# A change to a kernel

A Trainium2 kernel in raw Bass. Each change is traced through the code before it is run; then its result is given, and at the end why.

## The inputs

From the reference program:

~~~python
D_MODEL = 1024
BATCH = 1
SEQ = 1024
DEPTH = 1
D_MIX = D_MODEL
SB_HEAD_DIM = 64
D_SB = D_MIX // 2
SB_HEADS = D_SB // SB_HEAD_DIM
BLOCK_Q = 128
D_LRU = D_MIX // 4
LRU_BLOCKS = 4
LRU_BLOCK = D_LRU // LRU_BLOCKS
LRU_CONV_WIDTH = 4
LRU_C = 8.0
D_CONF = D_MIX // 4
CONF_CONV_WIDTH = 31
D_IN = 3 * D_SB + 2 * D_LRU + 2 * D_CONF
N_GROUPS = 4
EXPERTS_PER_GROUP = 8
N_EXPERTS = N_GROUPS * EXPERTS_PER_GROUP
TOP_K_FINE = 2
D_EXPERT = D_MODEL // 2
MOE_BLOCK = 256
EPS = 1e-6
DEPTH_2 = 2
GRID_W = 64
CTX_LEN = 256
DEEPNORM_ALPHA = (2 * DEPTH_2) ** 0.25
DEEPNORM_BETA = (8 * DEPTH_2) ** -0.25
LN_EPS = 1e-6
N_EVEN = (DEPTH_2 + 1) // 2
N_ODD = DEPTH_2 // 2
GLA_HEADS = 4
GLA_DK = 64
GLA_DV = 128
GLA_QK_W = GLA_HEADS * GLA_DK
GLA_V_W = GLA_HEADS * GLA_DV
GLA_GATE_RANK = 16
GLA_TAU = 16.0
GLA_CHUNK = 64
MLA_HEADS = 8
MLA_NOPE = 64
MLA_ROPE = 32
MLA_V = 64
MLA_Q_RANK = 256
MLA_KV_RANK = 128
MLA_V_W = MLA_HEADS * MLA_V
MLA_SCALE = (MLA_NOPE + MLA_ROPE) ** -0.5
def setup_inputs(seed=0):
    out = dict(first_inputs(seed))
    for name, value in second_inputs(seed + 1).items():
        if name != "x":
            out[name + "_2"] = value
    return out
def setup_inputs(seed=0):
    import zlib
    import numpy as np
    out = dict(_drawn_inputs(seed))
    spreads = {}
    factors = {'k_norm_g': 2.785,
     'lru_ba': 8.0,
     'lru_bx': 6.201,
     'conf_ln_b': 4.255,
     'conf_pw_b': 2.903,
     'ctx_2': 8.0,
     'c_ctx_2': 4.153,
     'ada_b_2': 5.148,
     'gla_b_2': 8.0,
     'gla_norm_g_2': 8.0,
     'mla_q_norm_g_2': 8.0,
     'mla_w_uq_2': 6.905,
     'mla_kv_norm_g_2': 8.0,
     'sgu_b_2': 4.841}
    for name, (base, spread) in spreads.items():
        noise = np.random.default_rng([zlib.crc32(name.encode()), seed]).standard_normal(out[name].shape)
        drawn = base * np.exp(spread * noise) if base else spread * noise
        out[name] = jnp.asarray(drawn.astype(out[name].dtype))
    for name, factor in factors.items():
        out[name] = (out[name] * factor).astype(out[name].dtype)
    return out
~~~

## The kernel

This version passes the check below. Parts that the changes do not touch are left out, as marked.

~~~python
from contextlib import ExitStack
import concourse.bass as bass
from concourse import mybir
F32 = mybir.dt.float32
F32R = mybir.dt.float32r
I32 = mybir.dt.int32
U32 = mybir.dt.uint32
ALU = mybir.AluOpType
ACT = mybir.ActivationFunctionType
AX = mybir.AxisListType.X
ADD, SUB, MUL, MAX, MIN = ALU.add, ALU.subtract, ALU.mult, ALU.max, ALU.min
EPS = 1e-6
# ... lines 13 to 15 left out
        self.sem, self.step, self.n, self.count = sem, step, 0, {}
    def up(self, *key):
        self.n += self.step
        assert not Signal.settled or self.count[key] == self.n, (self.sem, key)
        self.count[key] = self.n
        return self.sem, self.step
    def at(self, *key):
        return self.sem, self.count[key] if Signal.settled else self.count.get(key, 0)
# ... lines 24 to 26 left out
    def up(self, *key):
        return self.base.up(self.stage, *key)
    def at(self, *key):
        return self.base.at(self.stage, *key)
# ... lines 31 to 42 left out
    def wait_ge(self, sem, value):
        if value > self.had.get(id(sem), 0):
            self.had[id(sem)] = value
            self.e.wait_ge(sem, value)
    def then(self, ins, sig, *key):
        ins.then_inc(*sig.up(*key))
        self.wait_ge(*sig.at(*key))
class Ring:
    def __init__(self, banks):
        self.banks, self.bank, self.before, self.empty = banks, {}, {}, {}
        self.start()
    def start(self):
        self.at, self.held = {}, {}
    def take(self, key, order):
        n = self.at.get(order, 0)
        self.at[order] = n + 1
# ... lines 59 to 61 left out
        self.before[key] = self.held.get(b)
        self.held[b] = key
        return self.banks[b]
    def ps(self, *key):
        return self.banks[self.bank[key]]
    def emptied(self, *key):
        return self.empty.get(self.before[key], [])
    def frees(self, key, *counts):
        self.empty[key] = list(counts)
# ... lines 71 to 73 left out
T = 1024
NT = 8
D = 1024
CAP = 128
NEXP = 32
NOV = 15
NBLK = NEXP + NOV
K4 = 256
DFT_SCALE = float((T * 128.0) ** -0.5)
def constants():
# ... lines 84 to 87 left out
    parts = {
        "ident": s == t, "ones": s + t >= 0, "bd64": same, "sltu": s < t, "glaf": same & (s <= t), "glar": same & (s >= t),
    }
    ang = np.arange(128) * 2.0 * np.pi / 128
    c2 = np.arange(128)[:, None] * np.arange(128)[None, :] % 128
    parts["perm"] = (s // 32 == t // 32) & (s % 32 == (t + 16) % 32)
# ... lines 94 to 100 stand in the diff
    n = np.arange(T)
    a = np.concatenate([(n // 64).astype(np.float32)[:, None] * inv, (n % 64).astype(np.float32)[:, None] * inv], 1)
    a = a.astype(np.float32)
    cos, sin = np.cos(a).T, np.sin(a).T
    rope_c = np.tile(np.concatenate([cos, cos]), (4, 1))
# ... lines 106 to 112 left out
    return {
        "k_small": np.ascontiguousarray(np.concatenate(flat, 1)),
        "k_rope": np.stack([rope_c, rope_s]).astype(np.float32),
        "k_dft": cn.astype(np.float32),
    }
def build(nc, A, out):
# ... lines 119 to 125 stand in the diff
    NC = at
    ctx = ExitStack()
    with ctx:
# ... lines 129 to 135 stand in the diff
        sigs = []
        def sig(name, step=1):
            sigs.append(Signal(ctx.enter_context(nc.semaphore(name)), step))
            return sigs[-1]
        def load(name):
            return sig(name, 16)
        def mem(kb, shape, p=128):
            n = 1
            for s in shape:
                n *= s
            o = round(kb * K4)
            ap = MEM[0:p, o:o + n]
            if len(shape) == 2:
                ap = ap.rearrange("p (a b) -> p a b", a=shape[0])
            if len(shape) == 3:
                ap = ap.rearrange("p (a b c) -> p a b c", a=shape[0], b=shape[1])
            return ap
        rounds = {}
        def rounded(kb, n):
# ... lines 155 to 158 left out
        def cst(name):
            o, n = constants_at[name]
            return CS[:, o:o + n]
        small_at = [0]
# ... lines 163 to 169 stand in the diff
        def mm3(p, o, l, r, c, ls, rs, first, last):
            mm(p, o, l.hi[c][:, ls], r.hi[c][:, rs], first, False)
# ... lines 172 to 194 left out
        X = mem(0, [NT, D])
# ... lines 196 to 198 left out
        class Pieces:
            def __init__(self, name, pieces, loads):
# ... lines 201 to 203 left out
                slot = {}
# ... lines 205 to 209 left out
            def rows(self, kb, srcs, R, n):
# ... lines 211 to 231 left out
            def frees(self, i, count):
                self.free[i] = count
# ... lines 234 to 253 left out
        def piece(kb, src, col, n=256):
# ... lines 255 to 259 left out
        def proj3(p, key, w, col, src, t0, m=128, n=512):
# ... lines 261 to 275 left out
        class Turned:
# ... lines 277 to 337 left out
            def split_scalar(self, p):
                for q, c, m in self.blocks():
                    s_ = slice(512 * q, 512 * q + 128 * m)
# ... lines 341 to 356 left out
            def split_vector(self, p):
                p.wait_ge(*self.dve.at("norm", self.n // 2 * 2 - 1))
                for q, c, m in self.blocks():
                    s_ = slice(512 * q, 512 * q + 128 * m)
# ... lines 361 to 374 left out
        rows = mem(150, [256])
# ... lines 376 to 418 left out
            p.e.tensor_copy(ct, PB.ps("rows")[:, 0:94]).then_inc(*pro_dve.up("ct"))
# ... lines 420 to 448 left out
        in_pe, in_act, in_dve = sig("in_pe"), sig("in_act"), sig("in_dve")
# ... lines 450 to 694 left out
        AZ = (7,)
        def conf_tensor(p):
            for _ in range(62):
                yield
            for half in range(2):
                s0 = slice(512 * half, 512 * half + 512)
                cb = take(p, "cm", half, order=AZ)
# ... lines 702 to 707 left out
                cb = take(p, "cs", half, order=AZ)
# ... lines 709 to 715 left out
                for j in range(2):
                    cb = take(p, "cw", half, j, order=AZ)
# ... lines 718 to 792 left out
        def conf_pool(p):
            p.wait_ge(*pro_pe.at("rows"))
# ... lines 795 to 798 left out
        DV, DVD = mem(96, [NT, 512]), mem(TB, [NT, 512])
        STEP = rounded(162, 384)
        ITEMS = [(hp, qt) for hp in range(4) for qt in range(8)]
        N_AT = len(ITEMS)
        CHUNK = [(s, c) for s, (hp, qt) in enumerate(ITEMS) for c in range(1 + qt // 4)]
# ... lines 804 to 812 stand in the diff
        WL = [rounded(kb, 1024) for kb in (80, 84, 88, 92, 96, 100, 160, 164)]
# ... lines 814 to 823 stand in the diff
            p.wait_ge(*at_pe.at("t", N_AT - 1, 3))
            for i in range(NT):
                if i == 6:
                    p.wait_ge(*wo_dve.at(5))
                p.e.dma_start(X[:, i, :], xs[:, i, :]).then_inc(*x_in[i].up("again"))
        def steps_tensor(p):
            p.wait_ge(*at_act.at("step"))
# ... lines 831 to 856 left out
        def keys_tensor(p, s):
            hp, qt = ITEMS[s]
# ... lines 859 to 869 left out
        def turn_left_tensor(p, s):
            hp, qt = ITEMS[s]
# ... lines 872 to 881 left out
        def weighted_tensor(p, s):
            hp, qt = ITEMS[s]
# ... lines 884 to 890 left out
            for kb in range(2 * g + 2):
                parts = [(DV, 0, 256)] if kb < 2 * g else [(DVD, 0, 128), (DV, 128, 128)] if kb == 2 * g else [(DVD, 128, 128)]
# ... lines 893 to 898 left out
        def turn_left_copy(p, s):
            hp, qt = ITEMS[s]
# ... lines 901 to 934 left out
        def keep_scalar(p, s):
            hp, qt = ITEMS[s]
# ... lines 937 to 973 left out
        def left_vector(p, s):
            hp, qt = ITEMS[s]
            n = 128 * qt + 128
            p.wait_ge(*at_act.at("keep", CHUNK.index((s, qt // 4))))
            p.wait_ge(*at_pool.at("keep", s))
            for h in range(2):
                keep = KP[s % 3][:, h, 0:n][:, ::-1]
                p.e.tensor_tensor_scan(keep, keep, zero.broadcast_to([128, n]), 1.0, MUL, ADD).then_inc(*at_dve.up("left", s, h))
        def weighted_vector(p, s):
# ... lines 983 to 996 stand in the diff
                p.wait_ge(*at_act.at("keep", CHUNK.index((s, qt // 4))))
                p.e.affine_select(out=v, in_=v, compare_op=ALU.is_gt, fill=1.0, base=0, pattern=[[0, 2], [-1, 128]], channel_multiplier=1
                                  ).then_inc(*at_pool.up("keep", s))
# ... lines 1000 to 1067 left out
        def w_out_vector(p):
# ... lines 1069 to 1071 left out
            for i in range(NT):
                p.wait_ge(*x_in[i].at("again"))
                for q in range(2):
                    s_ = slice(512 * q, 512 * q + 512)
                    p.wait_ge(*wo_pe.at(i, q))
                    p.e.tensor_tensor(X[:, i, s_], PB.ps("wo", i, q), X[:, i, s_], ADD).then_inc(*wo_dve.up("x", i, q))
# ... lines 1078 to 1081 left out
                bn_row(p, n2_dve, i, X[:, i, :])
        ada_d = nc.dram_tensor("ada_d", [2, 2, 3072], F32).ap()
# ... lines 1084 to 1090 stand in the diff
        ada_pe, ada_act, ada_pool_ = sig("ada_pe"), sig("ada_act"), sig("ada_pool")
        def ada_pool(p):
# ... lines 1093 to 1102 left out
        def ada_fetch(p, i):
            g, k = i // 4, i % 4
            if i >= 5:
                p.wait_ge(*ada_pe.at(i - 5))
            if i == 5:
                p.wait_ge(*n2_pe.at("t", 0, 7))
                p.wait_ge(*h2_out.at(3))
# ... lines 1110 to 1127 left out
        def ada_tensor(p, i0, i1):
            for i in range(i0, i1):
                g, k = i // 4, i % 4
                ps = take_bank(p, 5 + g, "ada", g) if k == 0 else PB.ps("ada", g)
                if k == 0:
                    p.wait_ge(*ada_act.at("silu"))
                    p.wait_ge(*bias_in.at())
                    for j in range(4):
                        n = 4 * g + j
                        mm(p, ps[32 * j:32 * j + 32, :], cst("ident")[0:12, n:n + 1].broadcast_to([12, 32]), BIA, True, False)
                p.wait_ge(*ada_landed(i))
                for h in range(2):
                    for j in range(4):
                        last = mm(p, ps[32 * j:32 * j + 32, :], SCP[:, 2 * k + h, :], mem(ADA_AT[i][h], [2048])[:, 512 * j:512 * j + 512],
                                  False, k == 3 and h == 1)
                last.then_inc(*ada_pe.up(i))
        def ada_rows(p, g):
            p.wait_ge(*ada_pe.at(4 * g + 3))
            p.then(p.e.activation(ARW[g], PB.ps("ada", g), ACT.Copy), ada_act, "rows", g)
            PB.frees(("ada", g), ada_act.at("rows", g))
# ... lines 1148 to 1158 stand in the diff
        FEW = (0, 1, 2, 3, 4)
        wr_in, g2_in, h2_out, h2_rest_out = load("wr_in"), load("g2_in"), load("h2_out"), load("h2_rest_out")
        n2_pe, n2_act, n2_dve = sig("n2_pe"), sig("n2_act"), sig("n2_dve")
        def norm2_sync(p):
            p.wait_ge(*wo_pe.at(7, 1))
            p.e.dma_start(WR[:, :, 0:4], A["router_coarse"][0].rearrange("(p c) g -> p c g", c=8)).then_inc(*wr_in.up("c"))
# ... lines 1165 to 1172 stand in the diff
            p.wait_ge(*n2_act.at("rs"))
            p.wait_ge(*g2_in.at())
            for q in range(2):
                for j in range(4):
                    i = 4 * q + j
                    if i == 6:
                        p.wait_ge(*ada_pe.at(1))
                    p.e.scalar_tensor_tensor(H2[i], X[:, i, :], rs8[:, i:i + 1], G2R, MUL, MUL).then_inc(*n2_dve.up("h", i))
                for c in range(1, 8, 2):
                    p.wait_ge(*n2_pe.at("t", q, c))
                    p.e.tensor_copy(H2T[:, c, 512 * q:512 * q + 512], PB.ps("h2", q, c)).then_inc(*n2_dve.up("t", q, c))
                    PB.frees(("h2", q, c), n2_dve.at("t", q, c))
# ... lines 1185 to 1192 stand in the diff
                for j in range(4):
                    i = 4 * q + j
                    p.wait_ge(*n2_dve.at("h", i))
                    p.e.dma_start(h2d[128 * i:128 * i + 128, :], H2[i]).then_inc(*(h2_rest_out if q else h2_out).up(i))
                for c in range(0, 8, 2):
                    p.wait_ge(*n2_pe.at("t", q, c))
                    p.e.activation(H2T[:, c, 512 * q:512 * q + 512], PB.ps("h2", q, c), ACT.Copy).then_inc(*n2_act.up("t", q, c))
                    PB.frees(("h2", q, c), n2_act.at("t", q, c))
            p.wait_ge(*n2_pe.at("logits"))
# ... lines 1202 to 1204 left out
        def norm2_tensor(p):
            ada_tensor(p, 0, 2)
            for q in range(2):
                for c in range(8):
                    ps = take(p, "h2", q, c, order=FEW)
                    for j in range(4):
                        p.wait_ge(*n2_dve.at("h", 4 * q + j))
                        last = p.e.transpose(ps[:, 128 * j:128 * j + 128], H2[4 * q + j][:, c::8], cst("ident"))
                    last.then_inc(*n2_pe.up("t", q, c))
# ... lines 1214 to 1216 left out
            for c in range(8):
                for q in range(2):
                    p.wait_ge(*(n2_dve if c % 2 else n2_act).at("t", q, c))
                    last = mm(p, ps[64 * q:64 * q + 36, :], WR[:, c, :], H2T[:, c, 512 * q:512 * q + 512], c == 0, c == 7)
            last.then_inc(*n2_pe.up("logits"))
            p.wait_ge(*n2_act.at("logits"))
            for i in range(NT):
                q0 = 64 * (i // 4)
                ps = PB.ps("tokens", i // 4) if i % 4 else take(p, "tokens", i // 4, order=FEW)
# ... lines 1226 to 1232 stand in the diff
            for s in shape:
                n *= s
            ap = mem(rt_at[0], list(shape))
            rt_at[0] += n / 256
            return ap
        rt_pe, rt_act, rt_dve = sig("rt_pe"), sig("rt_act"), sig("rt_dve")
# ... lines 1239 to 1243 left out
        mc, ec, oc, sc, wg_ = tmp(8), tmp(8, 4), tmp(8, 4), tmp(8), tmp(8)
        mask, pen, LM = tmp(8, 32), tmp(8, 32), tmp(8, 32)
        m1, m2, o1, o2 = tmp(8), tmp(8), tmp(8, 32), tmp(8, 32)
        G1, G2 = small(8), small(8)
        e2, s2 = tmp(8), tmp(8)
# ... lines 1249 to 1269 stand in the diff
            for q in range(2):
                last = e.tensor_copy(L[:, 4 * q:4 * q + 4, :], PB.ps("tokens", q)[:, 0:144].rearrange("p (a b) -> p a b", a=4))
# ... lines 1272 to 1275 left out
            e.tensor_tensor(ec, LC, bcast(mc, 4), SUB).then_inc(*rt_dve.up("ec"))
            p.wait_ge(*rt_act.at("ec"))
# ... lines 1278 to 1302 left out
            p.wait_ge(*rt_pe.at("tot"))
# ... lines 1304 to 1312 left out
            p.then(e.tensor_tensor(BO, BO, cst("eidx"), SUB), rt_dve, "bo")
            p.wait_ge(*rt_pe.at("pos"))
# ... lines 1315 to 1317 left out
            p.then(e.tensor_tensor(OV, OV, BO.unsqueeze(1).broadcast_to([128, 8, 32]), MUL), rt_dve, "moved")
            p.then(e.tensor_tensor(PO, PO, OV, ADD), rt_dve, "slot")
            p.then(e.tensor_tensor(PO, PO, cst("eidx").unsqueeze(1).broadcast_to([128, 8, 32]), ADD), rt_dve, "place")
# ... lines 1321 to 1343 stand in the diff
            p.wait_ge(*rt_dve.at("d2"))
            p.e.activation(e2, e2, ACT.Exp).then_inc(*rt_act.up("e2"))
            for g in range(3):
                ada_rows(p, g)
        def router_tensor(p):
# ... lines 1349 to 1352 left out
            mm(p, ps[:, 0:256], cst("ones"), PR.rearrange("p a b -> p (a b)"), False, True).then_inc(*rt_pe.up("pos"))
            ps = take(p, "tot", order=FEW)
            p.wait_ge(*rt_dve.at("tot"))
# ... lines 1356 to 1374 stand in the diff
        for e in range(NEXP):
            turns += [(e, UW), (e + 1, GW), (e, DW)]
        pieces, place = [], {}
        for e, (nm, c, n) in turns:
            if e < NEXP:
                for q in range(2):
                    r = slice(c // 2 * q, c // 2 * q + c // 2)
                    place[nm, e, q] = len(pieces)
# ... lines 1383 to 1389 stand in the diff
        HTB = [mem(56, [4, 128]), mem(58, [4, 128])]
        YBE = [mem(60, [1024]), mem(192, [1024])]
        XH = [[rounded(o + 2 * q, 512) for q in range(4)] for o in (40, 176)]
# ... lines 1393 to 1403 stand in the diff
        def gather(p, n):
# ... lines 1405 to 1424 stand in the diff
            for e in range(NEXP):
                product_tensor(p, e, 1, (lambda: turn_tensor(p, e + 1)) if e + 1 < NEXP else None)
                if e + 1 < NEXP:
# ... lines 1428 to 1431 left out
        def turn_tensor(p, n):
            k = n % 2
            p.wait_ge(*rows_in[k].at(n))
            for q in range(2):
# ... lines 1436 to 1438 left out
                last.then_inc(*moe_pe.up("x", n, q))
        def product_tensor(p, n, v, middle):
            hi, lo = cols(XH[n % 2][0:2], 4), cols(XH[n % 2][2:4], 4)
            for q in range(2):
                i = place[("exp_w_gate", "exp_w_up")[v], n, q]
                if q == 0:
                    ps = take_bank(p, 2 + v, "gu", n, v)
                    p.wait_ge(*moe_dve.at("x", n, 1))
# ... lines 1447 to 1503 left out
        def product_scalar(p, n, v, middle):
# ... lines 1505 to 1508 left out
            if v == 0:
                p.wait_ge(*moe_pe.at("gu", n, 0, 1))
                if n >= 2:
                    p.wait_ge(*moe_dve.at("hd", n - 2))
                p.e.activation(SGB[n % 2], PB.ps("gu", n, 0), ACT.Silu).then_inc(*moe_act.up("silu", n))
                PB.frees(("gu", n, 0), moe_act.at("silu", n))
        def turn_hidden_scalar(p, n):
            p.wait_ge(*moe_pe.at("h", n))
            if n >= 2:
                p.wait_ge(*moe_pe.at("y", n - 2, 1, 1))
            p.e.activation(HH[n % 2][0], PB.ps("h", n), ACT.Copy).then_inc(*moe_act.up("h", n))
        def down_scalar(p, n):
            k = n % 2
            if n >= 2:
                p.wait_ge(*y_out[k].at(n - 2))
            for o in range(2):
# ... lines 1525 to 1532 stand in the diff
            product_vector(p, 0, 0, None)
            for e in range(NEXP):
                product_vector(p, e, 1, (lambda: turn_vector(p, e + 1)) if e + 1 < NEXP else None)
                if e + 1 < NEXP:
# ... lines 1537 to 1541 left out
        def turn_vector(p, n):
            for q in range(2):
                l = XH[n % 2][2 + q]
                p.wait_ge(*moe_act.at("x", n, q))
                if n >= 2:
                    p.wait_ge(*moe_pe.at("gu", n - 2, 1, 1))
                p.e.tensor_tensor(l, PB.ps("x", n, q), XH[n % 2][q].bitcast(F32), SUB).then_inc(*moe_dve.up("x", n, q))
                PB.frees(("x", n, q), moe_dve.at("x", n, q))
        def product_vector(p, n, v, middle):
# ... lines 1551 to 1554 left out
            if v == 1:
                p.wait_ge(*moe_pe.at("gu", n, 1, 1))
                p.wait_ge(*moe_act.at("silu", n))
                if n >= 2:
                    p.wait_ge(*moe_pe.at("h", n - 2))
                p.e.tensor_tensor(HDB[n % 2], PB.ps("gu", n, 1), SGB[n % 2], MUL).then_inc(*moe_dve.up("hd", n))
                PB.frees(("gu", n, 1), moe_dve.at("hd", n))
        def turn_hidden_vector(p, n):
            h, l = HH[n % 2]
            p.wait_ge(*moe_act.at("h", n))
            if n >= 2:
                p.wait_ge(*moe_pe.at("y", n - 2, 1, 1))
            p.e.tensor_tensor(l, PB.ps("h", n), h.bitcast(F32), SUB).then_inc(*moe_dve.up("h", n))
            PB.frees(("h", n), moe_dve.at("h", n))
        ov_pe, ov_act, ov_dve = sig("ov_pe"), sig("ov_act"), sig("ov_dve")
        ov_rows = [load("ov_rows0_in"), load("ov_rows1_in")]
        ov_w = [load("ov_gate_in"), load("ov_up_in"), load("ov_down_in")]
        ov_y = [load("ov_y0_out"), load("ov_y1_out")]
        past = sig("past_overflow")
        OVW = [mem(96, [8, 512]), mem(64, [8, 512]), mem(80, [4, 1024])]
        def overflow(p, name, body):
            p.wait_ge(*rt_dve.at("ei"))
            p.wait_ge(*moe_pe.at("y", NEXP - 1, 1, 1))
# ... lines 1578 to 1584 stand in the diff
                p.wait_ge(*ov_pe.at("y", NOV - 1, 1))
                for k in range(2):
                    p.wait_ge(*ov_y[k].at(NOV - 1 - (NOV - 1 - k) % 2))
# ... lines 1588 to 1599 left out
        def overflow_pool(p):
            for b in range(NOV):
                k = b % 2
# ... lines 1603 to 1610 stand in the diff
                p.wait_ge(*ov_rows[k].at(b))
                for q in range(2):
                    if b:
                        p.wait_ge(*ov_dve.at("x", b - 1, q))
# ... lines 1615 to 1617 left out
                for v in range(2):
                    p.wait_ge(*ov_w[v].at(b))
                    p.wait_ge(*ov_dve.at("x", b, 1))
                    if b:
                        p.wait_ge(*(ov_dve.at("hd", b - 1) if v else ov_act.at("silu", b - 1)))
# ... lines 1623 to 1625 left out
                p.wait_ge(*ov_dve.at("hd", b))
                if b:
                    p.wait_ge(*ov_act.at("h", b - 1))
# ... lines 1629 to 1632 left out
                p.wait_ge(*ov_act.at("h", b))
                for q in range(2):
                    if b:
                        p.wait_ge(*(ov_act if q else ov_dve).at("y", b - 1))
# ... lines 1637 to 1639 left out
        def overflow_scalar(p):
            for b in range(NOV):
                k = b % 2
                p.wait_ge(*ov_pe.at("gu", b, 0))
                if b >= 2:
                    p.wait_ge(*ov_dve.at("hd", b - 2))
                p.e.activation(SGB[k], banks[2], ACT.Silu).then_inc(*ov_act.up("silu", b))
# ... lines 1647 to 1649 left out
                p.e.activation(HTB[k], banks[4].rearrange("p (a b) -> p a b", a=4), ACT.Copy).then_inc(*ov_act.up("h", b))
                p.wait_ge(*ov_pe.at("y", b, 1))
# ... lines 1652 to 1660 stand in the diff
                for q in range(2):
                    p.wait_ge(*ov_pe.at("x", b, q))
                    if b >= 2:
                        p.wait_ge(*ov_pe.at("gu", b - 2, 1))
                    p.e.tensor_copy(XTB[k][:, 4 * q:4 * q + 4, :], banks[q].rearrange("p (a b) -> p a b", a=4)
                                    ).then_inc(*ov_dve.up("x", b, q))
                p.wait_ge(*ov_pe.at("gu", b, 1))
                p.wait_ge(*ov_act.at("silu", b))
                if b >= 2:
                    p.wait_ge(*ov_pe.at("h", b - 2))
                p.e.tensor_tensor(HDB[k], banks[3], SGB[k], MUL).then_inc(*ov_dve.up("hd", b))
                p.wait_ge(*ov_pe.at("y", b, 0))
# ... lines 1673 to 1698 stand in the diff
                p.e.dma_start(x2d[i], X[:, i, :]).then_inc(*x2_out.up(i))
        gbc, gnc, qnc, kvc = small(4), small(1), small(2), small(1)
        cols_in, mods_in = load("cols2_in"), load("mods_in")
        SH, SCL = {}, {}
        for key in ("l0", "c0", "l1"):
# ... lines 1704 to 1721 left out
        def mods_pool(p):
# ... lines 1723 to 1728 left out
            for key, l, r in (("l0", 0, 0), ("c0", 0, 1), ("l1", 1, 0)):
                p.e.dma_start(SH[key], ada_d[l, r, 0:1024].rearrange("(p c) -> p c", c=8)).then_inc(*mods_in.up(key, 0))
# ... lines 1731 to 1736 stand in the diff
        def even_norms_vector(p):
            p.wait_ge(*mods_in.at("l1", 1))
# ... lines 1739 to 1770 left out
        for n_, key in enumerate(plain):
# ... lines 1772 to 1820 left out
        def even_tensor(p, norms):
# ... lines 1822 to 1835 left out
            none = iter(())
# ... lines 1837 to 1849 left out
        def even_elementwise(p, who, split, norms):
# ... lines 1851 to 1871 left out
            none = iter(())
# ... lines 1873 to 2465 left out
        class Post:
# ... lines 2467 to 2527 left out
            def vector(self, p):
                self.before(p)
                p.wait_ge(*self.rows_in[0].at())
                for i in range(NT):
                    p.wait_ge(*self.arrived(i))
                    for q in range(2):
                        s_ = slice(512 * q, 512 * q + 512)
# ... lines 2535 to 2778 left out
        def out_of_dft(p, g_):
# ... lines 2780 to 2784 left out
            p.e.tensor_tensor(MINUS[g_], PLUS[g_], PB.ps("dft", g_, 1), SUB).then_inc(*od_dve.up("minus", g_))
# ... lines 2786 to 2797 left out
        def out_sync(p):
            for i in range(NT):
                p.wait_ge(*post1.pool.at("x", i))
                p.e.dma_start(od[:, i, :], X[:, i, :]).then_inc(*out_done.up(i))
            p.wait_ge(*out_done.at(7))
            p.wait_ge(*x2_out.at(7))
# ... lines 2804 to 2812 stand in the diff
        def sync(e):
# ... lines 2814 to 2827 left out
        def tensor(e):
# ... lines 2829 to 2833 left out
            attention_tensor(p, conf)
# ... lines 2835 to 2840 stand in the diff
            even_norms_tensor(p)
# ... lines 2842 to 2893 left out
        def gpsimd(e):
            p = On(e)
# ... lines 2896 to 2905 stand in the diff
        Signal.settled = False
# ... lines 2907 to 2912 left out
        block = ctx.enter_context(nc.Block())
# ... lines 2914 to 2934 left out
~~~

## The check

Each version is built for the chip and then run in the instruction-level simulator with its race detector on. The run must end, and the outputs must be finite and agree with the reference within bounds. A version can fail by a data race, a semaphore race, a deadlock, NaN or inf, wrong values, a read of memory that it has not written, or a refusal by the build. The simulator fills memory that was never written with NaN and refuses most reads of bytes that still belong to an earlier tile.

## Change 1, to the kernel above

~~~diff
--- before.py
+++ after.py
@@ -94,7 +94,8 @@
     u = np.arange(256)[None, :]
     parts["step"] = 1.0 * (s == u - 1) - 1.0 * (s == u)
     parts["iota"] = t + 0.0 * s
-    parts["tok"] = s + 128.0 * np.arange(8)[None, :]
+    token = s + 128.0 * np.arange(8)[None, :]
+    parts["row"] = np.repeat(2.0 * token + 1.0, 2, axis=1) + np.arange(16)[None, :] % 2
     parts["eidx"] = 128.0 * t[:, :32] + 0.0 * s
     parts["dftc"] = np.concatenate([np.cos(ang)[c2], np.sin(ang)[c2]], 1)
     inv = np.float32(10000.0) ** (-np.arange(8, dtype=np.float32) / 8)
@@ -119,7 +120,7 @@
     constants_at = {}
     at = 0
     for name, n in (("ident", 128), ("ones", 128), ("bd64", 128),
-                    ("sltu", 128), ("glaf", 128), ("glar", 128), ("perm", 128), ("step", 256), ("iota", 128), ("tok", 8), ("eidx", 32),
+                    ("sltu", 128), ("glaf", 128), ("glar", 128), ("perm", 128), ("step", 256), ("iota", 128), ("row", 16), ("eidx", 32),
                     ("dftc", 256)):
         constants_at[name] = (at, n)
         at += n
@@ -129,7 +130,7 @@
         MEM = ctx.enter_context(nc.sbuf_tensor("mem", [128, 401 * K4 // 2], F32))
         mem_at = nc.sbuf_base - 401 * K4 * 2
         CS = ctx.enter_context(nc.sbuf_tensor("cst", [128, NC - 256], F32))
-        SM = ctx.enter_context(nc.sbuf_tensor("small", [128, 540], F32))
+        SM = ctx.enter_context(nc.sbuf_tensor("small", [128, 534], F32))
         PSM = ctx.enter_context(nc.psum_tensor("psm", [128, 8, 512], F32))
         PB = Ring([PSM[:, i, :] for i in range(8)])
         banks = PB.banks
@@ -163,7 +164,7 @@
         def small(n):
             o = small_at[0]
             small_at[0] += n
-            assert small_at[0] <= 540, small_at
+            assert small_at[0] <= 534, small_at
             return SM[:, o:o + n]
         def mm(p, o, l, r, start, stop):
             return p.e.matmul(o, l, r, start=start, stop=stop, skip_group_check=True)
@@ -804,9 +805,7 @@
         TURNS = [(s, b) for s, (hp, qt) in enumerate(ITEMS) for b in range(1 + qt // 2)]
         at_pe, at_act, at_dve, at_pool = sig("at_pe"), sig("at_act"), sig("at_dve"), sig("at_pool")
         zero = small(1)
-        zrow = mem(44, [512])
-        ysl = nc.dram_tensor("ysl", [NBLK * 128, D], F32).ap()
-        ysl_zero, wo_in = load("ysl_zero"), [load("wo0_in"), load("wo1_in")]
+        wo_in = [load("wo0_in"), load("wo1_in")]
         w_o = A["w_out"][0].rearrange("(j p) n -> p j n", p=128)
         WO = [mem(kb, [1024]) for kb in (80, 84, 88, 92, 24, 28, 160, 164)]
         WH = [rounded(kb, 1024) for kb in (112, 128, 116, 132, 120, 136, 124, 140)]
@@ -814,10 +813,6 @@
         WO_HI = {12: 0, 14: 1, 20: 2, 22: 3, 27: 4, 29: 5}
         wo_act, wo_dve, wo_pe = [Later(x, "wo") for x in (at_act, at_dve, at_pe)]
         def attention_sync(p):
-            p.wait_ge(*at_pool.at("zrow"))
-            for b in range(NEXP, NBLK):
-                p.e.dma_start(ysl[128 * b:128 * b + 128, :].rearrange("p (q n) -> p q n", q=2),
-                              zrow.unsqueeze(1).broadcast_to([128, 2, 512])).then_inc(*ysl_zero.up(b))
             p.wait_ge(*at_pe.at("last", 7))
             for j in range(8):
                 p.e.dma_start(WO[j], w_o[:, j, :]).then_inc(*wo_in[j // 4].up(j))
@@ -983,14 +978,10 @@
             hp, qt = ITEMS[s]
             g, G = qt // 2, s // 2
             p.wait_ge(*at_pe.at("pv", G))
-            if hp == 3:
-                p.wait_ge(*ysl_zero.at(NBLK - 1))
             p.e.tensor_copy(YT[:, hp, 256 * g:256 * g + 256], PB.ps("pv", G)[:, 0:256]).then_inc(*at_dve.up("y", G))
             PB.frees(("pv", G), at_dve.at("y", G))
         def attention_pool(p):
             conf_pool(p)
-            p.wait_ge(*in_pe.at("v", 7))
-            p.e.memset(zrow, 0.0).then_inc(*at_pool.up("zrow"))
             for s in range(N_AT):
                 hp, qt = ITEMS[s]
                 v = KP[s % 3][:, :, 128 * qt:128 * qt + 128]
@@ -1084,7 +1075,7 @@
         cnd = small(16)
         SCP = mem(192.5, [8, 32])
         BIA = mem(62, [512], p=12)
-        ARW = [mem(49 + 2 * g, [512]) for g in range(3)]
+        ARW = [mem(kb, [512]) for kb in (32, 51.5, 53.5)]
         ADA_AT = [(144, 152), (184.5, 104), (64, 72), (80, 88), (160, 168), (112, 120), (184.5, 176), (64, 72), (80, 88), (160, 168), (112, 120),
                   (184.5, 176)]
         cond_in, bias_in, ada_out = load("cond_in"), load("ada_bias_in"), load("ada_out")
@@ -1148,11 +1139,10 @@
             for j in range(4):
                 n = 4 * g + j
                 p.e.dma_start(ada_d[n // 6, :, 512 * (n % 6):512 * (n % 6) + 512], ARW[g][32 * j:32 * j + 2, :]).then_inc(*ada_out.up(n))
-        h2d = nc.dram_tensor("h2d", [T + 1, D], F32).ap()
-        std = nc.dram_tensor("std", [NBLK * 128, 1], I32).ap()
+        h2d = nc.dram_tensor("h2d", [T, D], F32).ap()
+        y2d = nc.dram_tensor("y2d", [2 * T, D], F32).ap()
         H2T = mem(128, [8, T])
         WR = mem(33, [8, 36])
-        zr = mem(56, [1024], p=1)
         G2R = mem(196, [1024])
         H2 = [mem(kb, [D]) for kb in (112, 116, 120, 124, 96, 100, 104, 108)]
         LT = mem(60, [512])
@@ -1165,8 +1155,6 @@
             p.e.dma_start(WR[:, :, 4:36], A["router_fine"][0].rearrange("(p c) g -> p c g", c=8)).then_inc(*wr_in.up("all"))
             p.e.dma_start(BIA, A["ada_b_2"].rearrange("l (h n) -> (l h) n", n=512)).then_inc(*bias_in.up())
         def norm2_vector(p):
-            p.wait_ge(*wo_pe.at(7, 1))
-            p.e.memset(zr, 0.0).then_inc(*n2_dve.up("zr"))
             p.wait_ge(*n2_dve.at("mv", 7))
             p.then(p.e.tensor_tensor(sq8, mvv[:, :, 0], mvv[:, :, 0], MUL), n2_dve, "sq")
             p.e.tensor_tensor(sq8, sq8, mvv[:, :, 1], ADD).then_inc(*n2_dve.up("ms"))
@@ -1185,8 +1173,6 @@
         def norm2_scalar(p):
             ada_silu(p)
             p.e.preload_act_table_set(LN_EXP)
-            p.wait_ge(*n2_dve.at("zr"))
-            p.e.dma_start(h2d[T:T + 1, :], zr).then_inc(*h2_out.up("pad"))
             p.wait_ge(*n2_dve.at("ms"))
             rsqrt(p, rs8, sq8, 1, n2_act, "rs").then_inc(*n2_act.up("rs"))
             for q in range(2):
@@ -1226,7 +1212,7 @@
                 last = p.e.transpose(ps[:, 36 * (i % 4):36 * (i % 4) + 36], LT[q0:q0 + 36, 128 * (i % 4):128 * (i % 4) + 128],
                                      cst("ident")[q0:q0 + 36, q0:q0 + 36])
             last.then_inc(*n2_pe.up("tokens"))
-            ada_tensor(p, 4, 12)
+            ada_tensor(p, 4, 9)
         rt_at = [34.5]
         def tmp(*shape):
             n = 1
@@ -1249,21 +1235,22 @@
         OO, PR, TOT = tmp(8, 32), tmp(8, 32), tmp(32)
         NV, NVI, CN, ON, BO = tmp(32), tmp(32), tmp(32), tmp(32), tmp(32)
         PO, OV, PS_ = tmp(8, 32), tmp(8, 32), tmp(8, 2)
-        POSI = small(16).bitcast(I32).rearrange("p (a b) -> p a b", a=8)
-        TOKI = small(8).bitcast(I32)
         EB, EF = tmp(15, 32), tmp(16)
         EI = small(16).bitcast(I32)
-        INI = mem(60, [128], p=NBLK).bitcast(I32)
-        STI = mem(60.5, [128], p=NBLK).bitcast(I32)
-        STF = mem(61, [128], p=NBLK)
-        TAB = small(NBLK).bitcast(I32)
-        std_init, std_set, std_in = load("std_init"), load("std_set"), load("std_in")
+        SLOT, BLK, RH, SL = tmp(16), tmp(16), mem(56, [16, NBLK]), mem(34.5, [16, 128])
+        ROW, TOK = tmp(NBLK), tmp(NBLK)
+        TABS = small(2 * NBLK).bitcast(I32)
+        TAB, TROW = TABS[:, 0:NBLK], TABS[:, NBLK:2 * NBLK]
         def onehot(p, o, i, v, n, iota, idx, *key):
             p.then(p.e.tensor_tensor(o, i, bcast(v, n), ALU.is_equal), rt_dve, "eq", *key)
             p.then(p.e.tensor_scalar(o, o, -64.0, 64.0, MUL, ADD), rt_dve, "far", *key)
             p.then(p.e.tensor_tensor(o, o, iota, ADD), rt_dve, "at", *key)
             p.then(p.e.tensor_reduce(idx, o, AX, MIN), rt_dve, "first", *key)
             p.then(p.e.tensor_tensor(o, iota, bcast(idx, n), ALU.is_equal), rt_dve, "hot", *key)
+        def whole(p, o, i, n, *key):
+            p.then(p.e.tensor_scalar(o, i, 1.0 / n, -0.5 * (n - 1) / n, MUL, ADD), rt_dve, "middle", *key)
+            p.then(p.e.tensor_scalar(o, o, 8388608.0, None, ADD), rt_dve, "rounded", *key)
+            p.then(p.e.tensor_scalar(o, o, 8388608.0, None, SUB), rt_dve, "whole", *key)
         def router_vector(p):
             e = p.e
             p.wait_ge(*n2_pe.at("tokens"))
@@ -1321,23 +1308,34 @@
             for k, o in enumerate((o1, o2)):
                 p.then(e.tensor_tensor(OV, PO, o, MUL), rt_dve, "of", k)
                 p.then(e.tensor_reduce(PS_[:, :, k], OV, AX, ADD), rt_dve, "pos", k)
-            e.tensor_copy(POSI, PS_).then_inc(*rt_dve.up("posi"))
-            e.tensor_copy(TOKI, cst("tok")).then_inc(*rt_dve.up("toki"))
+            place_ = PS_.rearrange("p a b -> p (a b)")
+            whole(p, BLK, place_, 128, "block")
+            e.scalar_tensor_tensor(SLOT, BLK, -128.0, place_, MUL, ADD).then_inc(*rt_dve.up("slot in block"))
+            p.then(e.tensor_tensor(RH, cst("iota")[:, 0:NBLK].unsqueeze(1).broadcast_to([128, 16, NBLK]),
+                                   BLK.unsqueeze(2).broadcast_to([128, 16, NBLK]), ALU.is_equal), rt_dve, "in block")
+            e.tensor_tensor(RH, RH, cst("row").unsqueeze(2).broadcast_to([128, 16, NBLK]), MUL).then_inc(*rt_dve.up("row in block"))
+            p.wait_ge(*rt_dve.at("slot in block"))
+            for i in range(4):
+                s_ = slice(4 * i, 4 * i + 4)
+                e.tensor_tensor(SL[:, s_, :], cst("iota").unsqueeze(1).broadcast_to([128, 4, 128]),
+                                SLOT[:, s_].unsqueeze(2).broadcast_to([128, 4, 128]), ALU.is_equal).then_inc(*rt_dve.up("in slot", i))
             io15 = cst("iota")[:, 0:15].unsqueeze(2).broadcast_to([128, 15, 32])
             p.then(e.tensor_tensor(EB, NVI.unsqueeze(1).broadcast_to([128, 15, 32]), io15, ALU.is_le), rt_dve, "eb")
             p.then(e.tensor_reduce(EF[:, 0:15], EB, AX, ADD), rt_dve, "ef")
             p.then(e.tensor_scalar(EF[:, 0:15], EF[:, 0:15], 31.0, None, MIN), rt_dve, "ef31")
             p.then(e.tensor_copy(EF[:, 15:16], NVI[:, 31:32]), rt_dve, "en")
             e.tensor_copy(EI, EF).then_inc(*rt_dve.up("ei"))
-            e.memset(INI, T).then_inc(*rt_dve.up("ini"))
         def table_vector(p):
+            p.wait_ge(*rt_pe.at("tab"))
+            ps = PB.ps("tab")[:, 0:NBLK]
+            p.then(p.e.tensor_scalar(ROW, ps, 0.0, 8192.0, ALU.is_equal, MUL), rt_dve, "none")
+            p.then(p.e.scalar_tensor_tensor(ROW, ps, -1.0, ROW, ADD, ADD), rt_dve, "row")
+            PB.frees(("tab",), rt_dve.at("row"))
+            whole(p, TOK, ROW, 2, "token")
+            p.e.tensor_copy(TAB, TOK).then_inc(*rt_dve.up("tab"))
+            p.e.tensor_copy(TROW, ROW).then_inc(*rt_dve.up("rows"))
             for i in range(3):
                 WE.split_vector(p, i)
-            p.wait_ge(*std_in.at())
-            p.e.tensor_copy(STF, STI).then_inc(*rt_dve.up("stf"))
-            p.wait_ge(*rt_pe.at("tab"))
-            p.e.tensor_copy(TAB, PB.ps("tab")[:, 0:NBLK]).then_inc(*rt_dve.up("tab"))
-            PB.frees(("tab",), rt_dve.at("tab"))
         def router_scalar(p):
             p.wait_ge(*rt_dve.at("ec"))
             p.e.activation(ec, ec, ACT.Exp).then_inc(*rt_act.up("ec"))
@@ -1356,19 +1354,16 @@
             mm(p, ps[:, 0:32], cst("ones"), TOT, True, True).then_inc(*rt_pe.up("tot"))
         def table_tensor(p):
             ps = take(p, "tab", order=FEW)
-            p.wait_ge(*rt_dve.at("stf"))
-            p.e.transpose(ps[:, 0:NBLK], STF, cst("ident")[0:NBLK, 0:NBLK]).then_inc(*rt_pe.up("tab"))
-        def router_pool(p):
-            p.wait_ge(*rt_dve.at("ini"))
-            p.e.dma_start(std[:, :].rearrange("(b s) o -> b (s o)", s=128), INI).then_inc(*std_init.up())
-            p.wait_ge(*rt_dve.at("toki"))
-            p.wait_ge(*std_init.at())
-            for i in range(NT):
-                for k in range(2):
-                    p.e.indirect_dma_start(out=std[:, :], out_offset=bass.IndirectOffsetOnAxis(ap=POSI[:, i, k:k + 1].bitcast(U32), axis=0),
-                                           in_=TOKI[:, i:i + 1], in_offset=None).then_inc(*std_set.up(i, k))
-            p.wait_ge(*std_set.at(7, 1))
-            p.e.dma_start(STI, std[:, :].rearrange("(b s) o -> b (s o)", s=128)).then_inc(*std_in.up())
+            for i in range(16):
+                p.wait_ge(*rt_dve.at("row in block"))
+                p.wait_ge(*rt_dve.at("in slot", i // 4))
+                last = mm(p, ps[:, 0:NBLK], SL[:, i, :], RH[:, i, :], i == 0, i == 15)
+            last.then_inc(*rt_pe.up("tab"))
+        def rows_pool(p):
+            p.wait_ge(*n2_dve.at("h", 7))
+            p.e.memset(XGB[0], 0.0).then_inc(*moe_pool.up(0))
+            p.wait_ge(*ada_pe.at(11))
+            p.e.memset(XGB[1], 0.0).then_inc(*moe_pool.up(1))
         RING = [96, 64, 80, 112, 128, 144, 160]
         GW, UW, DW = ("exp_w_gate", 8, 512), ("exp_w_up", 8, 512), ("exp_w_down", 4, 1024)
         turns = [(0, GW)]
@@ -1383,7 +1378,7 @@
                     pieces.append((RING[len(pieces) % len(RING)], [(A[nm][0, e].rearrange("(p c) n -> p c n", c=c)[:, r, :], 0, n)],
                                    c // 2, n))
         WE = Pieces("experts", pieces, slot_in)
-        XGB = [mem(32, [1024]), mem(36, [1024])]
+        XGB = [mem(196, [1024]), mem(188, [1024])]
         XTB = [mem(40, [8, 128]), mem(44, [8, 128])]
         SGB = [mem(48, [512]), mem(50, [512])]
         HDB = [mem(52, [512]), mem(54, [512])]
@@ -1393,11 +1388,11 @@
         HH = [[rounded(o + 2 * q, 512) for q in range(2)] for o in (56, 184)]
         rows_in = [load("rows0_in"), load("rows1_in")]
         y_out = [load("y0_out"), load("y1_out")]
-        moe_pe, moe_act, moe_dve = sig("moe_pe"), sig("moe_act"), sig("moe_dve")
+        moe_pe, moe_act, moe_dve, moe_pool = sig("moe_pe"), sig("moe_act"), sig("moe_dve"), sig("moe_pool")
         def cols(parts, n):
             return [x[:, 128 * c:128 * c + 128] for x in parts for c in range(n)]
         def experts_sync(p):
-            first = {0: [n2_pe.at("t", 1, 7), h2_rest_out.at(7), ysl_zero.at(NBLK - 1)], 1: [ada_pe.at(7)], 2: [ada_pe.at(8)],
+            first = {0: [n2_pe.at("t", 1, 7), h2_rest_out.at(7)], 1: [ada_pe.at(7)], 2: [ada_pe.at(8)],
                      3: [ada_pe.at(10)], 4: [n2_pe.at("logits")], 5: [n2_pe.at("logits")], 6: [ada_pe.at(9)]}
             for i in range(len(pieces)):
                 WE.fetch(p, i, *first.get(i, []))
@@ -1405,20 +1400,29 @@
             k = n % 2
             if n >= 2:
                 p.wait_ge(*moe_pe.at("x", n - 2, 1))
+            p.wait_ge(*moe_pool.at(k))
             p.e.indirect_dma_start(out=XGB[k], out_offset=None, in_=h2d,
-                                   in_offset=bass.IndirectOffsetOnAxis(ap=TAB[:, n:n + 1].bitcast(U32), axis=0)
-                                   ).then_inc(*rows_in[k].up(n))
+                                   in_offset=bass.IndirectOffsetOnAxis(ap=TAB[:, n:n + 1].bitcast(U32), axis=0),
+                                   bounds_check=T - 1, oob_is_err=False).then_inc(*rows_in[k].up(n))
+        def scatter(p, n):
+            k = n % 2
+            p.wait_ge(*rt_dve.at("rows"))
+            p.wait_ge(*moe_act.at("y", n, 1))
+            p.e.indirect_dma_start(out=y2d, out_offset=bass.IndirectOffsetOnAxis(ap=TROW[:, n:n + 1].bitcast(U32), axis=0),
+                                   in_=YBE[k], in_offset=None, bounds_check=2 * T - 1, oob_is_err=False).then_inc(*y_out[k].up(n))
         def experts_pool(p):
             p.wait_ge(*rt_dve.at("tab"))
             p.wait_ge(*h2_out.at(3))
             p.wait_ge(*h2_rest_out.at(7))
-            p.wait_ge(*rt_act.at("e2"))
             gather(p, 0)
             gather(p, 1)
             mods_pool(p)
             for e in range(2, NEXP):
                 p.wait_ge(*moe_dve.at("hd", e - 2))
                 gather(p, e)
+                scatter(p, e - 2)
+            for e in range(NEXP - 2, NEXP):
+                scatter(p, e)
         def experts_tensor(p):
             turn_tensor(p, 0)
             product_tensor(p, 0, 0, None)
@@ -1525,8 +1529,6 @@
                 p.wait_ge(*moe_pe.at("y", n, 1, o))
                 p.e.activation(YBE[k][:, 512 * o:512 * o + 512], PB.ps("y", n, o), ACT.Copy).then_inc(*moe_act.up("y", n, o))
                 PB.frees(("y", n, o), moe_act.at("y", n, o))
-            p.wait_ge(*moe_act.at("y", n, 1))
-            p.e.dma_start(ysl[128 * n:128 * n + 128, :], YBE[k]).then_inc(*y_out[k].up(n))
         def experts_vector(p):
             p.wait_ge(*ada_out.at(11))
             turn_vector(p, 0)
@@ -1578,7 +1580,6 @@
             p.wait_ge(*moe_act.at("y", NEXP - 1, 1))
             for k in range(2):
                 p.wait_ge(*y_out[k].at(NEXP - 2 + k))
-            p.wait_ge(*ysl_zero.at(NBLK - 1))
             had = dict(p.had)
             with p.e.If(p.e.value_load(EI[0:1, 15:16], min_val=0, max_val=15) > 0):
                 body(p)
@@ -1603,8 +1604,17 @@
                 if b >= 2:
                     p.wait_ge(*ov_pe.at("x", b - 2, 1))
                 p.e.indirect_dma_start(out=XGB[k], out_offset=None, in_=h2d,
-                                       in_offset=bass.IndirectOffsetOnAxis(ap=TAB[:, NEXP + b:NEXP + b + 1].bitcast(U32), axis=0)
-                                       ).then_inc(*ov_rows[k].up(b))
+                                       in_offset=bass.IndirectOffsetOnAxis(ap=TAB[:, NEXP + b:NEXP + b + 1].bitcast(U32), axis=0),
+                                       bounds_check=T - 1, oob_is_err=False).then_inc(*ov_rows[k].up(b))
+                if b:
+                    overflow_scatter(p, b - 1)
+            overflow_scatter(p, NOV - 1)
+        def overflow_scatter(p, b):
+            k = b % 2
+            p.wait_ge(*ov_act.at("y", b))
+            p.wait_ge(*ov_dve.at("y", b))
+            p.e.indirect_dma_start(out=y2d, out_offset=bass.IndirectOffsetOnAxis(ap=TROW[:, NEXP + b:NEXP + b + 1].bitcast(U32), axis=0),
+                                   in_=YBE[k], in_offset=None, bounds_check=2 * T - 1, oob_is_err=False).then_inc(*ov_y[k].up(b))
         def overflow_tensor(p):
             for b in range(NOV):
                 k = b % 2
@@ -1652,9 +1662,6 @@
                 if b >= 2:
                     p.wait_ge(*ov_y[k].at(b - 2))
                 p.e.activation(YBE[k][:, 512:1024], banks[6], ACT.Copy).then_inc(*ov_act.up("y", b))
-                p.wait_ge(*ov_act.at("y", b))
-                p.wait_ge(*ov_dve.at("y", b))
-                p.e.dma_start(ysl[128 * (NEXP + b):128 * (NEXP + b) + 128, :], YBE[k]).then_inc(*ov_y[k].up(b))
         def overflow_vector(p):
             for b in range(NOV):
                 k = b % 2
@@ -1673,26 +1680,22 @@
                 if b >= 2:
                     p.wait_ge(*ov_y[k].at(b - 2))
                 p.e.tensor_copy(YBE[k][:, 0:512], banks[5]).then_inc(*ov_dve.up("y", b))
-        CB = [mem(32 + 4 * i, [1024]) for i in range(8)]
-        cb_in = [load(f"cb{i}_in") for i in range(8)]
+        CB = [mem(32 + 8 * i, [2, 1024]) for i in range(4)]
+        cb_in = [load(f"cb{i}_in") for i in range(4)]
         x2d = nc.dram_tensor("x2d", [NT, 128, D], F32).ap()
         x2_out, cb_dve = load("x2_out"), sig("cb_dve")
-        def combine_pool(p):
-            p.wait_ge(*rt_dve.at("posi"))
-            for k in range(16):
-                i, q = k // 2, k % 2
-                if k >= 8:
-                    p.wait_ge(*cb_dve.at(k - 8))
-                p.e.indirect_dma_start(out=CB[k % 8], out_offset=None, in_=ysl,
-                                       in_offset=bass.IndirectOffsetOnAxis(ap=POSI[:, i, q:q + 1].bitcast(U32), axis=0)
-                                       ).then_inc(*cb_in[k % 8].up(k))
+        def combine_sync(p):
+            for i in range(NT):
+                if i >= 4:
+                    p.wait_ge(*cb_dve.at(2 * i - 7))
+                p.e.dma_start(CB[i % 4], y2d[256 * i:256 * i + 256, :].rearrange("(p k) d -> p k d", k=2)).then_inc(*cb_in[i % 4].up(i))
         def combine_vector(p):
             for k in range(16):
                 i, q = k // 2, k % 2
                 if q:
                     p.wait_ge(*cb_dve.at(k - 1))
-                p.wait_ge(*cb_in[k % 8].at(k))
-                p.e.scalar_tensor_tensor(X[:, i, :], CB[k % 8], (G1, G2)[q][:, i:i + 1], X[:, i, :], MUL, ADD).then_inc(*cb_dve.up(k))
+                p.wait_ge(*cb_in[i % 4].at(i))
+                p.e.scalar_tensor_tensor(X[:, i, :], CB[i % 4][:, q, :], (G1, G2)[q][:, i:i + 1], X[:, i, :], MUL, ADD).then_inc(*cb_dve.up(k))
         def combine_scalar(p):
             for i in range(NT):
                 p.wait_ge(*cb_dve.at(2 * i + 1))
@@ -1731,6 +1734,7 @@
                 p.e.dma_start(SCL[key], ada_d[l, r, 1024:2048].rearrange("(p c) -> p c", c=8)).then_inc(*mods_in.up(key, 1))
         def even_sync(p):
             p.e.dma_start(CXR, A["ctx_2"][0].rearrange("(t p) d -> p t d", p=128)).then_inc(*ctx_in.up())
+            combine_sync(p)
             first = {0: [nC.all_there()], 3: []}
             for i in range(len(WV.pieces)):
                 WV.fetch(p, i, *first.get(i, []))
@@ -2804,9 +2808,6 @@
             p.wait_ge(*x3_out.at(7))
             p.wait_ge(*h2_out.at(3))
             p.wait_ge(*h2_rest_out.at(7))
-            p.wait_ge(*ysl_zero.at(NBLK - 1))
-            p.wait_ge(*std_init.at())
-            p.wait_ge(*std_set.at(7, 1))
             p.wait_ge(*ada_out.at(11))
             for k in range(2):
                 p.wait_ge(*y_out[k].at(NEXP - 2 + k))
@@ -2835,6 +2836,7 @@
             w_out_tensor(p)
             norm2_tensor(p)
             router_tensor(p)
+            ada_tensor(p, 9, 12)
             table_tensor(p)
             experts_tensor(p)
             overflow(p, "tensor", overflow_tensor)
@@ -2896,10 +2898,9 @@
             prologue_pool(p)
             attention_pool(p)
             ada_pool(p)
-            router_pool(p)
+            rows_pool(p)
             experts_pool(p)
             overflow(p, "gpsimd", overflow_pool)
-            combine_pool(p)
             up_pool_copies(p)
             post0.pool_rows(p)
             post1.pool_rows(p)
~~~

### Trace

1. The diff, in order.
- Constants: `tok` (8 columns) becomes `row` (16); `small` shrinks from 540 to 534.
- Attention: `zrow`, `ysl`, `ysl_zero`, and their waits on sync, vector and pool go.
- Ada: `ARW` moves to 32, 51.5 and 53.5; `ada_tensor(9, 12)` moves behind `router_tensor`.
- Norm2: `zr`, the pad row and `std` go; `h2d` has T rows; `y2d` is new.
- Router: `SLOT, BLK, RH, SL, ROW, TOK, TABS`, `whole`, and a 16-matmul table replace the DRAM scatter.
- Pool: `rows_pool` clears `XGB` (now 196 and 188) under `moe_pool`.
- Experts and overflow: bounded gathers, and pool scatters into `y2d`.
- Combine: `CB` is four 8 KiB buffers, loaded by sync in `even_sync`.

2. Space. CS goes from 1320 to 1328 floats, so 5280 to 5312 bytes. SM goes from 2160 to 2136 bytes. MEM is 205312 bytes. The total is 212752 before and 212760 after, with about 208 KiB usable. If sizes are padded to 32 bytes, both sums are 212768. `small` loses 16+8+47 = 71 columns and gains 94, so it needs 23 more; most of its calls are left out, so the assert against 534 cannot be summed.

3. Does the removed attention code carry an order something else needs? The pool wait on `in_pe.at("v", 7)` only guarded the memset of `zrow`; its next access to `KP` has `at_act.at("keep", ...)`. Sync still waits `at_pe.at("last", 7)` before loading `WO`. The wait on `ysl_zero` before writing `YT` protected the source `zrow`, which is gone. Nothing is left open here.

4. Norm2. The vector wait `wo_pe.at(7, 1)` went with `zr`, but `w_out_vector` waits `wo_pe.at(i, q)` through i=7, q=1 on the same engine first. Scalar's `zr` wait is followed by `n2_dve.at("ms")`, which is later still. `h2_out.at(3)` now counts four stores, and counts are recomputed by `Signal`.

5. Router arithmetic. `place_` has column 2i+k. For x = 128b+r, `whole` forms b + (r-63.5)/128, within 0.497 of b, and adding and subtracting 2^23 rounds to b. `SLOT = place - 128*BLK`. `RH[token, 2i+k, block]` holds `row` = 2(128i+p)+1+k where the block matches. The matmul sums `SL[:, i, :]` transposed times `RH[:, i, :]`, so ps[slot, block] is the row plus 1, or 0 if empty. `ROW` is ps-1, or 8191 if empty. `TOK`: row 2t+1 gives t+0.25, rounded to t; 8191 gives 4095. Bounds 1023 and 2047 drop the empty slots. The values suit fp32.

6. Same-engine order in that block. `BLK` comes through `then`; `SLOT` is waited for by `rt_dve.at("slot in block")`; the in-place multiply of `RH` follows a `then`. PE waits "row in block" and "in slot" i//4, and `table_vector` waits `rt_pe.at("tab")`. `ROW` and `TOK` are chained by `then`. Closed.

7. Does `SL` at 34.5 to 42.5 overwrite a live temporary? It covers the first 2048 floats of `tmp`. Counting L as 288, then 24, 88, 768, 16, 512, 16, `OO` ends at 1968, `PR` at 2224, `TOT` at 2256; `NV` to `BO` lie to 2416, `PO`, `OV`, `PS_` to 2944. So `o1`, `o2`, `e2`, `OO` and part of `PR` are covered. `o1` and `o2` were read in the k loop before. PE's reads of `PR` precede `rt_pe.at("pos")`, which vector has waited for. `e2` belongs to scalar until `rt_act.at("e2")`; the gate computation and its wait are in left-out lines of `router_vector`. The printed remainder of the vector program no longer reads `e2`, so no failure is shown.

8. Other placements. `RH` spans 56 to 58.94: `LT` starts at 60, `HH[0]` is written after the table. `ARW[0]` 32 to 34 overlaps `WR` (33 to 34.125), but `ada_rows` follows `rt_dve.at("d2")`, after the logits. `ARW[1]`, `ARW[2]` overlap `SGB[1]` and `HDB`; `experts_vector` first waits `ada_out.at(11)`, and the silu needs matmuls that need that vector work. `ROW` just above 48 lies past `XH[0]` (40 to 48) and touches `SGB[0]`, written behind `turn_vector`, which follows the "rows" copy.

9. `XGB[0]` at 196 to 200 replaces `G2R`; pool waits `n2_dve.at("h", 7)`, its last reader. `XGB[1]` at 188 to 192 lies in ada block 11 (184.5 to 192.5); pool waits `ada_pe.at(11)`. `moe_pool` is 1 then 2, and gather waits for its own value. The memsets matter, since skipped rows keep old bytes: zeros at first, then finite rows of an earlier expert.

10. Can the moved `ada_tensor(9, 12)` deadlock? PE finishes `router_tensor` on vector results; vector waits scalar's exponentials, which come before `ada_rows`. Fetch 11 waits `ada_pe.at(6)`, earlier on PE. Piece 3 waits `ada_pe.at(10)`, but `split_vector` now follows the table. No cycle.

11. Pool loop. At e=2 it waits hd 0, gathers 2, scatters 0 after `moe_act.at("y", 0, 1)`. That y needs gather 1, already issued. In the middle, y(e-2) needs `rows_in` e-1, issued an iteration earlier. `down_scalar` for n waits `y_out` n-2, scattered in iteration n without needing y(n-1). The last two scatters follow the loop. `YBE[k]` has one scatter in flight per semaphore. Overflow does the same one block behind: y(b) needs scatter b-2, issued in iteration b-1.

12. Do the two parities' scatters race in `y2d`? Destinations are disjoint, each assignment having one slot. The old `std` scatters were also issued without waits between them to distinct rows. Against the reader, `overflow` waits both `y_out` and, when taken, both `ov_y`; sync's call is in left-out lines.

13. Combine. Block i reads rows 256i+2p+k, matching `row`-1. For i=4 sync waits `cb_dve.at(1)`, both halves of block 0; for i=7, `at(7)`. Vector waits `cb_in[i % 4].at(i)`. All 2048 rows are written, so no NaN is read. The `CXR` load stays ahead, and `WV` fetches now queue behind combine; what vector does before combine is left out. Pool now reaches `up_pool_copies` without the `cb_dve` waits; its own waits are left out.

14. Weighing: every printed suspicion closes. The riskiest new access is the gather into `XGB[1]` with skipped rows, closed by `p.wait_ge(*ada_pe.at(11))`, the memset and `moe_pool.at(k)`. The remaining doubts are the `small` total and the left-out waits on `e2` and in `up_pool_copies`. The forecast is a pass.

Verdict before the run: it passes the check (chance of passing: 77 in 100).

### Result

The version produced NaN or inf.

~~~text
NonfiniteError: y2d has 1024 nan elements, 0.390625%
~~~

## Trying a fix

The message counts 1024 NaN elements as 0.390625%, so 262144 were read: 256 rows of 1024, one `combine_sync` load, with one row of `y2d` never scattered. Step 5's claim that `whole` rounds to b fails in block 0. For places 0 to 31 the "middle" value (x-63.5)/128 lies between -0.496 and -0.254. Adding 8388608.0 lands just below 2^23, where fp32 spacing is 0.5, so the sum is 8388607.5 and `BLK` becomes -0.5. No iota column equals that, so `RH` loses those assignments and their rows stay unwritten; likely just one is in this load. The fault is in the new helper's two constants. The repair needs spacing 1 on both sides of the bias; mending `whole` also covers `TOK`, whose row 0 gives -0.25, right only by a tie.

~~~diff
--- before.py
+++ after.py
@@ -1250,6 +1250,6 @@
         def whole(p, o, i, n, *key):
             p.then(p.e.tensor_scalar(o, i, 1.0 / n, -0.5 * (n - 1) / n, MUL, ADD), rt_dve, "middle", *key)
-            p.then(p.e.tensor_scalar(o, o, 8388608.0, None, ADD), rt_dve, "rounded", *key)
-            p.then(p.e.tensor_scalar(o, o, 8388608.0, None, SUB), rt_dve, "whole", *key)
+            p.then(p.e.tensor_scalar(o, o, 12582912.0, None, ADD), rt_dve, "rounded", *key)
+            p.then(p.e.tensor_scalar(o, o, 12582912.0, None, SUB), rt_dve, "whole", *key)
         def router_vector(p):
             e = p.e
~~~

With 12582912.0, which is 1.5 times 2^23, every sum lies between 2^23 and 2^24, where fp32 holds exactly the integers. Fractions of at most 0.497 then round to the wanted block, negative ones included, and `TOK` keeps its values up to 4095. Counts, waits and space do not change. What may still be hidden lies after the combine load: the left-out waits of `up_pool_copies`, or the final values. A pass is likely. Chance of passing: 82 in 100.

The patched version passed the check.

The run bears out the cause: two constants changed, the counts and waits unchanged, and the check passes; it was not run on a chip. The patch cures the fault, adds no order and gives up no part of the change. `BLK` and `TOK` both go through `whole`, so no second place is left to mend. That just one lost row fell in that load remains an inference, and the waits of `up_pool_copies` are left-out lines.

## Why change 1 failed

The rule is fp32 spacing applied to the code's constants: from 2^23 to 2^24 fp32 steps by 1, and just below 2^23 by 0.5, so adding and subtracting 2^23 is sure to round to the nearest integer only while the argument is from 0 to 2^23, or too slightly negative for the sum to leave 2^23.

Before the change no place was split into a block and a slot: `e.tensor_copy(POSI, PS_)` used the whole places directly as addresses.

VectorE computes in FP32 by the Trainium skill, so a chip would likely lose the rows too and add whatever DRAM held (not run).

The trace in hindsight. Step 5 went wrong. It found the argument to be "within 0.497 of b" and concluded that "adding and subtracting 2^23 rounds to b", which assumes spacing 1 on both sides of 2^23. It tried no place with b = 0 and r below 64, where the argument of the block division is negative. Putting x = 0 into `MUL, ADD` was enough to show it from the printed constant.

Step 13's "All 2048 rows are written, so no NaN is read" rested on that and is false. Step 9's claim about rows skipped by the gather stands.

Step 14 ranked the `XGB[1]` gather as riskiest, though `y2d`, never cleared, depended on this rounding.

To carry over. When a change rounds by adding and subtracting a large constant, run the smallest and the largest input: with 2^23, a negative argument can leave the sum below 2^23, where fp32 steps by 0.5. Where a scatter is the only writer of a buffer, check that every index value survives the arithmetic.
